# A change to a kernel

A Trainium2 kernel in raw Bass. Each change is traced through the code before it is run; then its result is given, and at the end why.

## The inputs

From the reference program:

~~~python
D_MODEL = 1024
BATCH = 1
SEQ = 256
DEPTH = 2
DEC_BATCH = 1
DEC_SEQ = 256
PAST_LEN = 128
CHUNK = 128
A_GROUPS = 8
A_WIDTH = D_MODEL
A_GROUP_DIM = A_WIDTH // A_GROUPS
B_HEADS = 8
B_HEAD_DIM = D_MODEL // (2 * B_HEADS)
B_WIDTH = B_HEADS * 2 * B_HEAD_DIM
Q_BLOCK = 128
ATTN_SCALE = B_HEAD_DIM ** -0.5
N_BUCKETS = 32
MAX_DIST = 128
D_FF = 2816
CONV_W = 3
EPS = 1e-6
SPLITS = (A_WIDTH, 2 * A_WIDTH, 2 * A_WIDTH + B_WIDTH, 2 * A_WIDTH + 2 * B_WIDTH,
          2 * A_WIDTH + 3 * B_WIDTH, 2 * A_WIDTH + 3 * B_WIDTH + D_MODEL)
IN_COLS = 2 * A_WIDTH + 3 * B_WIDTH + 2 * D_MODEL
kernel_name = "hybrid_sgu_diffattn_encoder"
_drawn_inputs = setup_inputs
def setup_inputs(seed: int = 0) -> dict:
    key = jax.random.key(seed)
    ks = jax.random.split(key, 20)
    f32 = jnp.float32
    nrm = lambda k, shape, scale: jax.random.normal(k, shape, f32) * scale
    return {
        "x_prompt": nrm(ks[0], (BATCH, SEQ, D_MODEL), 1.0),
        "x_sample": nrm(ks[1], (DEC_BATCH, DEC_SEQ, D_MODEL), 1.0),
        "rel_bias": nrm(ks[2], (N_BUCKETS, B_HEADS), 0.5),
        "g_mix": 1.0 + nrm(ks[3], (DEPTH, D_MODEL), 0.02),
        "w_in": nrm(ks[4], (DEPTH, D_MODEL, IN_COLS), D_MODEL ** -0.5),
        "sgu_g": 1.0 + nrm(ks[5], (DEPTH, A_WIDTH), 0.02),
        "sgu_w": nrm(ks[6], (DEPTH, A_GROUPS, CHUNK, CHUNK), 0.5 * CHUNK ** -0.5),
        "sgu_b": 1.0 + nrm(ks[7], (DEPTH, A_GROUPS, CHUNK), 0.1),
        "lam_qk": nrm(ks[8], (DEPTH, 4, B_HEAD_DIM), 0.1),
        "sub_g": 1.0 + nrm(ks[9], (DEPTH, 2 * B_HEAD_DIM), 0.02),
        "w_br": nrm(ks[10], (DEPTH, 2, A_WIDTH, D_MODEL), A_WIDTH ** -0.5),
        "w_out": nrm(ks[11], (DEPTH, D_MODEL, D_MODEL), D_MODEL ** -0.5),
        "g_ffn": 1.0 + nrm(ks[12], (DEPTH, D_MODEL), 0.02),
        "w_up": nrm(ks[13], (DEPTH, D_MODEL, 2 * D_FF), D_MODEL ** -0.5),
        "conv_w": nrm(ks[14], (DEPTH, CONV_W, 2 * D_FF), CONV_W ** -0.5),
        "conv_b": nrm(ks[15], (DEPTH, 2 * D_FF), 0.02),
        "w_down": nrm(ks[16], (DEPTH, D_FF, D_MODEL), D_FF ** -0.5),
        "g_final": 1.0 + nrm(ks[17], (D_MODEL,), 0.02),
    }
def setup_inputs(seed=0):
    import zlib
    import numpy as np
    out = dict(_drawn_inputs(seed))
    spreads = {}
    factors = {'sgu_g': 8.0, 'sub_g': 5.281, 'g_ffn': 3.088, 'conv_b': 2.908, 'g_final': 2.869}
    for name, (base, spread) in spreads.items():
        noise = np.random.default_rng([zlib.crc32(name.encode()), seed]).standard_normal(out[name].shape)
        drawn = base * np.exp(spread * noise) if base else spread * noise
        out[name] = __import__('jax').numpy.asarray(drawn.astype(out[name].dtype))
    for name, factor in factors.items():
        out[name] = (out[name] * factor).astype(out[name].dtype)
    return out
~~~

## The kernel

This version passes the check below. Parts that the changes do not touch are left out, as marked.

~~~python
import math
import numpy as np
import concourse.bass as bass
from concourse import mybir
F32 = mybir.dt.float32
F32R = mybir.dt.float32r
ALU = mybir.AluOpType
ACT = mybir.ActivationFunctionType
AX = mybir.AxisListType
P = 128
D_MODEL = 1024
KT = D_MODEL // P
SEQ = 256
REQS = 2
N = REQS * SEQ
TOK = N // P
DEPTH = 2
HEADS = 8
GROUPS = 8
D_FF = 2816
FT = D_FF // P
CONV_W = 3
EPS = 1e-6
N_BUCKETS = 32
MAX_DIST = 128
ATTN_SCALE = 64 ** -0.5
CW = 256
PAIRS = D_MODEL // CW
FSLOT = D_FF // CW
DCH = [(0, 8), (8, 7), (15, 7)]
COL_U, COL_VA, COL_Q, COL_K, COL_VB, COL_GA, COL_GB = (D_MODEL * i for i in range(7))
S_R = 0
S_U = S_R + 4 * PAIRS
S_M1 = S_U + PAIRS
S_M2 = S_M1 + 2 * PAIRS
S_O = S_M2 + 2 * PAIRS
S_F = S_O + PAIRS
S_D = S_F + 2 * FSLOT
SLOTS = S_D + 3 * PAIRS
HALVES = 2 * SLOTS
EVACS = 2 * S_D + 2 * PAIRS
UNITS = 4 * HEADS
assert SLOTS % 2 == 0
def kd(s):
    s %= SLOTS
    return KD_BESIDE if 4 <= s < S_M1 else KD_FIRST if s < 4 else KD_REST
KD_FIRST, KD_BESIDE, KD_REST = 4, 1, 3
C_CONV = 0
C_NEXT = 4 * 2 * FT
C_FFN = C_NEXT + KT
C_FIRST = C_FFN + KT
C_SUB = C_FIRST + KT
C_ONE = C_SUB + 1
C_LAM = C_ONE + 1
C_SUBS = C_LAM + 1
NPAR = C_SUBS + 1
ROWS2 = C_ONE - P
def lam_init(layer):
    return 0.8 - 0.6 * math.exp(-0.3 * layer)
def bucket_onehot():
    f = np.float32
    half = N_BUCKETS // 2
    exact = half // 2
    rel = np.arange(-(SEQ - 1), SEQ)
    dist = np.abs(rel)
    big = exact + (np.log(np.maximum(dist, 1).astype(f) / f(exact)) / f(math.log(MAX_DIST / exact))
                   * f(half - exact)).astype(np.int32)
    bucket = np.where(rel > 0, half, 0) + np.where(dist < exact, dist, np.minimum(big, half - 1))
    return np.ascontiguousarray((bucket[None, ::-1] == np.arange(N_BUCKETS)[:, None]).astype(f))
def encoder_kernel(nc, x_prompt, x_sample, rel_bias, g_mix, w_in, sgu_g, sgu_w, sgu_b, lam_qk, sub_g,
                   w_br, w_out, g_ffn, w_up, conv_w, conv_b, w_down, g_final, y_prompt, y_sample):
    onehot = nc.inline_tensor(bucket_onehot(), "bucket_onehot")
    x_spill = nc.dram_tensor("x_spill", [P, KT, N], F32, kind="Internal")
    bias_rows = nc.dram_tensor("bias_rows", [HEADS, 2 * SEQ], F32, kind="Internal")
    KB = 1024
    first_byte = -(-nc.sbuf_base // 64) * 64
    def sb(name, at_kb, shape, dt=F32):
        return nc.alloc_sbuf_tensor_at(name, shape, dt, offset=first_byte + int(at_kb * KB))
# ... lines 79 to 85 left out
    def small(name, shape):
        t = nc.alloc_sbuf_tensor_at(name, shape, F32, offset=first_byte + small_at[0])
        small_at[0] += -(-4 * math.prod(shape[1:]) // 32) * 32
        assert small_at[0] <= 87 * KB
        return t
# ... lines 91 to 93 left out
    ones = small("ones", [P, P])
    junk = small("junk", [P, CW])
    rms_col = small("rms_col", [P, TOK])
    eps = small("eps", [P, 1])
# ... lines 98 to 109 left out
    yb_lo = sb("yb_lo", 119, [P, HEADS, N], F32R)
    m_hi = sb("m_hi", 103, [P, KT, N], F32R)
    m_lo = sb("m_lo", 119, [P, KT, N], F32R)
    q_st = [sb(f"q_st{i}", kb, [P, 2, N], F32R) for i, kb in enumerate((163, 131, 151))]
    k_hi = [sb(f"k_hi{i}", kb, [P, 2, N], F32R) for i, kb in enumerate((195, 135, 155))]
    k_lo = [sb(f"k_lo{i}", kb, [P, 2, N], F32R) for i, kb in enumerate((199, 139, 159))]
    qk_f32 = [sb(f"qk_f32_{i}", 115 + 2 * i, [P, N]) for i in range(2)]
    v_tok = [sb(f"v_tok{i}", 143 + 4 * i, [P, TOK, CW]) for i in range(2)]
    x_res = sb("x_res", 135, [P, KT, N])
    u_t = sb("u_t", 151, [P, KT, N])
    bias_t = sb("bias_t", 167, [P, HEADS, 3 * P])
    logit = [sb(f"logit{i}", 179 + 2 * i, [P, 2, SEQ]) for i in range(2)]
# ... lines 122 to 124 left out
    head_sq = sb("head_sq", 191, [P, N])
    head_rms = sb("head_rms", 193, [P, N])
# ... lines 127 to 152 left out
    bias_v = sb("bias_v", 187, [HEADS, 2 * SEQ])
    gain_fin = sb("gain_fin", 199, [P, D_MODEL])
    y_tok = sb("y_tok", 151, [P, TOK, D_MODEL])
    bank = [nc.alloc_psum_tensor(f"bank{i}", [P, 512], F32) for i in range(8)]
    LOGIT, TRANS, HEAD = 4, 6, 7
    def f32(ap):
        return ap.bitcast(F32)
    sem = nc.alloc_semaphore
# ... lines 161 to 174 left out
    par_ok = sem("par_ok")
    qk_hi_ok = sem("qk_hi_ok")
    qk_lo_vector = sem("qk_lo_vector")
    k_lo_pool = sem("k_lo_pool")
    spilled, reloaded = sem("spilled"), sem("reloaded")
    bias_in, sguw_in, sgu_in = sem("bias_in"), sem("sguw_in"), sem("sgu_in")
    sguw_t, sguw_ok = sem("sguw_t"), sem("sguw_ok")
    qk_done, biased, max_ok, exp_ok = sem("qk_done"), sem("biased"), sem("max_ok"), sem("exp_ok")
    recip_ok, wt_ok, map1_ok, attn_ok = sem("recip_ok"), sem("wt_ok"), sem("map1_ok"), sem("attn_ok")
    trans_done, attn_t_ok, pv_done = sem("trans_done"), sem("attn_t_ok"), sem("pv_done")
    head_o_ok, head_sq_ok, head_ss = sem("head_o_ok"), sem("head_sq_ok"), sem("head_ss")
    head_ln_ok, head_rms_ok, head_y_ok = sem("head_ln_ok"), sem("head_rms_ok"), sem("head_y_ok")
# ... lines 187 to 201 left out
    Y_ORDER = range(TOK)
    Y_BANKS = (4, 5, 6, 0, 1)
    PAR_LOADS = 7
    X_BANK = (2, 3, 4, 5, 6, 7, 2, 3)
    KEPT_LATE = (5, 4, 3, 2)
    SETUP_EVACS = KT
    def evac_n(l, e):
        return l * EVACS + (SETUP_EVACS + e + 1)
    def slot_evac(s, half):
        return 2 * s + half
    def down_evac(pair, half):
        return 2 * S_D + 2 * pair + half
    def proj_n(l, s, half, off=0):
        return l * HALVES + off + (2 * s + half + 1)
    def units(i):
        return i // 4, (i // 2) % 2, i % 2
# ... lines 218 to 225 left out
            def load(s, src, off=0, n=8):
                sp.wait_ge(lo_vector, l * SLOTS + off + (s + 1))
                sp.wait_ge(lo_pool, l * SLOTS + off + (s + 1))
                sp.dma_start(raw[s % 2][:, 0:n, :], src).then_inc(raw_in[s % 2], 16)
            def block_of(w, col, kt=(0, 8)):
                v = w[bass.ds(l, 1)].rearrange("a (t p) c -> p (a t) c", p=P)
                return v[:, kt[0]:kt[0] + kt[1], bass.ds(col, CW)]
# ... lines 233 to 289 left out
    def _(pool):
        nc.gpsimd.memset(ident[:, :], 0.0).then_inc(ident_ok, 1)
        pool.wait_ge(ident_ok, 1)
        nc.gpsimd.affine_select(out=ident[:, :], in_=ident[:, :], compare_op=ALU.not_equal, fill=1.0, base=0,
                                pattern=[[-1, P]], channel_multiplier=1).then_inc(ident_ok, 1)
        nc.gpsimd.memset(junk[:, :], 0.0).then_inc(lo_pool, 2)
        def add_squares(norm):
            for m in range(1, KT):
                pool.wait_ge(sq_ok, norm * KT + (m + 1))
                if m == 1:
                    nc.gpsimd.tensor_tensor(sq_sum[:, :], sq[0][:, :], sq[1][:, :], ALU.add).then_inc(sum_ok, 1)
                else:
                    pool.wait_ge(sum_ok, norm * (KT - 1) + (m - 1))
                    nc.gpsimd.tensor_tensor(sq_sum[:, :], sq_sum[:, :], sq[m % 2][:, :], ALU.add)\
                      .then_inc(sum_ok, 1)
                yield m
        pool.wait_ge(hi_split, 2)
        nc.gpsimd.tensor_tensor(w_lo[0][:, kd(0):, :], raw[0][:, kd(0):, :], f32(w_hi[0][:, kd(0):, :]), ALU.subtract)\
          .then_inc(lo_pool, 1)
        with pool.Fori(0, DEPTH) as l:
            def split(s, off=0, n=8):
                p_ = s % 2
                pool.wait_ge(hi_split, 2 * (l * SLOTS + off) + 2 * (s + 1))
                nc.gpsimd.tensor_tensor(w_lo[p_][:, kd(s):n, :], raw[p_][:, kd(s):n, :], f32(w_hi[p_][:, kd(s):n, :]),
                                        ALU.subtract).then_inc(lo_pool, 1)
            def k_parts(p, half):
                t, hi, lo = qk_f32[half], k_hi[(2 * p + half) % 3], k_lo[(2 * p + half) % 3]
                pool.wait_ge(qk_hi_ok, l * 16 + 4 * p + (half + 3))
                for m in range(2):
                    rows = slice(64 * m, 64 * m + 64)
                    nc.gpsimd.tensor_tensor(lo[rows, m, :], t[rows, :], f32(hi[rows, m, :]), ALU.subtract)\
                      .then_inc(k_lo_pool, 1)
                    pool.wait_ge(k_lo_pool, l * 16 + 4 * p + (2 * half + m + 1))
            split(1)
            for p in range(PAIRS):
                split(4 * p + 2)
                k_parts(p, 0)
                split(4 * p + 3)
                k_parts(p, 1)
                split(4 * p + 4)
                split(4 * p + 5)
            split(S_U + 2)
# ... lines 332 to 354 left out
    def _(sc):
        def norm_operands(norm, m, ready, scale):
            sc.wait_ge(evacuated, ready)
            nc.scalar.activation(xg_hi[:, m, :], x_res[:, m, :], ACT.Identity, scale=scale).then_inc(xg_hi_ok, 1)
            if m >= 2:
                sc.wait_ge(sum_ok, norm * (KT - 1) + max(1, m - 2))
            else:
                sc.wait_ge(sum_ok, norm * (KT - 1))
            nc.scalar.activation(sq[m % 2][:, :], x_res[:, m, :], ACT.Square).then_inc(sq_ok, 1)
        def split_slot(l, s, off=0, n=8, free=True):
            sc.wait_ge(raw_in[s % 2], (l * SLOTS + off) * 8 + 16 * (s // 2 + 1))
            if free:
                sc.wait_ge(proj_done, proj_n(l, s - 2, 1, 2 * off))
            nc.scalar.activation(w_hi[s % 2][:, 0:kd(s), :], raw[s % 2][:, 0:kd(s), :], ACT.Copy).then_inc(hi_split, 1)
            nc.scalar.activation(w_hi[s % 2][:, kd(s):n, :], raw[s % 2][:, kd(s):n, :], ACT.Copy).then_inc(hi_split, 1)
        def norm_rms(norm):
            sc.wait_ge(ss_done, norm + 1)
            nc.scalar.activation(ln_buf[:, :], bank[HEAD][:, :], ACT.Ln, scale=1.0 / D_MODEL, bias=eps[:, :])\
              .then_inc(log_ok, 1)
            sc.wait_ge(log_ok, norm + 1)
            nc.scalar.activation(rms[:, :], ln_buf[:, :], ACT.Exp, scale=-0.5).then_inc(rms_ok, 1)
# ... lines 376 to 396 left out
        for m in range(KT):
            sc.wait_ge(setup_t, m + 1 if m < KT - 2 else m + 2)
            nc.scalar.activation(xg_hi[:, m, :], bank[X_BANK[m]][:, :], ACT.Identity,
                                 scale=par_all[:, 0, C_FIRST + m:C_FIRST + m + 1]).then_inc(xg_hi_ok, 1)
            if m == 2:
                split_slot(0, 0, free=False)
# ... lines 403 to 409 left out
        sc.wait_ge(setup_c, 2 * DEPTH + 1)
        nc.scalar.dma_start(bias_rows.ap()[:, 0:2 * SEQ - 1], bias_v[:, 0:2 * SEQ - 1]).then_inc(bias_out, 16)
        with sc.Fori(0, DEPTH) as l:
            def split(s, off=0, n=8, free=True):
                split_slot(l, s, off, n, free)
            def qk_hi(p, o):
                h, t = 2 * p + o % 2, qk_f32[o % 2]
                sc.wait_ge(evacuated, evac_n(l, slot_evac(S_R + 4 * p + o // 2, o % 2)))
                if h >= 3:
                    sc.wait_ge(qk_done, l * UNITS + 4 * (h - 2))
                if (p, o) == (0, 3):
                    sc.wait_ge(spilled, l * 16 + 16)
                for m in range(2):
                    rows, other = slice(64 * m, 64 * m + 64), slice(64 - 64 * m, 128 - 64 * m)
                    dst = (q_st if o < 2 else k_hi)[h % 3]
                    last = nc.scalar.activation(dst[rows, m, :], t[rows, :], ACT.Copy)
                    if o >= 2:
                        last = nc.scalar.activation(dst[other, m, :], t[rows, :], ACT.Copy)
                last.then_inc(qk_hi_ok, 1)
            def exps(r, i):
                a = 8 * r + i
                sc.wait_ge(max_ok, l * UNITS + a + 1)
                for m in range(2):
                    nc.scalar.activation(logit[i % 2][:, m, :], logit[i % 2][:, m, :], ACT.Exp,
                                         bias=neg_max[i % 2][:, m:m + 1],
                                         accum_out=exp_sum[i % 2][:, m:m + 1]).then_inc(exp_ok, 1)
            def turned(r, i):
                a, j, (_h, _r, qt) = 8 * r + i, i // 2, units(i)
                sc.wait_ge(trans_done, l * UNITS + a + 1)
                if 4 * r + j >= 2 and qt == 0:
                    sc.wait_ge(pv_done, l * 16 + 4 * r + j - 1)
                nc.scalar.activation(attn_t[j % 2][:, :, qt * P:(qt + 1) * P],
                                     bank[TRANS][:, 0:2 * P].rearrange("p (k q) -> p k q", k=2), ACT.Copy)\
                  .then_inc(attn_t_ok, 1)
            def head_out(h):
                if h:
                    sc.wait_ge(yb_lo_ok, l * HEADS + h)
                sc.wait_ge(pv_done, l * 16 + 2 * h + 2)
                nc.scalar.activation(head_o[:, :], bank[HEAD][:, :], ACT.Copy).then_inc(head_o_ok, 1)
                sc.wait_ge(head_o_ok, l * HEADS + h + 1)
                nc.scalar.activation(head_sq[:, :], head_o[:, :], ACT.Square).then_inc(head_sq_ok, 1)
            def head_norm(h):
                sc.wait_ge(head_ss, l * HEADS + h + 1)
                nc.scalar.activation(head_rms[:, :], bank[HEAD][:, :], ACT.Ln, scale=1.0 / P, bias=eps[:, :])\
                  .then_inc(head_ln_ok, 1)
                sc.wait_ge(head_ln_ok, l * HEADS + h + 1)
                nc.scalar.activation(head_rms[:, :], head_rms[:, :], ACT.Exp, scale=-0.5).then_inc(head_rms_ok, 1)
            def head_hi(h):
                sc.wait_ge(head_y_ok, l * HEADS + h + 1)
                nc.scalar.activation(yb_hi[:, h, :], head_o[:, :], ACT.Copy).then_inc(yb_hi_ok, 1)
            def va_squares(p, half):
                sc.wait_ge(evacuated, evac_n(l, slot_evac(S_R + 4 * p + 3, half)))
                for t in (2 * half, 2 * half + 1):
                    n = 4 * p + t
                    if n:
                        sc.wait_ge(va_sq_ok, l * 16 + n)
                    nc.scalar.activation(junk[:, :], va[:, p, t, :], ACT.Square,
                                         accum_out=va_sq[:, t, p:p + 1]).then_inc(va_sq_ok, 1)
            def attention_window(r, i):
                if r and i < 2:
                    turned(r - 1, 6 + i)
                if i >= 2:
                    turned(r, i - 2)
                if i + 1 < 8:
                    exps(r, i + 1)
                elif r + 1 < PAIRS:
                    exps(r + 1, 0)
                if i == 6:
                    head_out(2 * r)
                if i == 7:
                    head_norm(2 * r)
                if r and i == 0:
                    head_hi(2 * r - 2)
                if r and i == 3:
                    head_norm(2 * r - 1)
                if r and i == 5:
                    head_hi(2 * r - 1)
            for i in range(8):
                if i % 2 == 0:
                    split(i // 2 + 1, free=i // 2 + 1 >= 2)
# ... lines 490 to 502 left out
            for r in range(PAIRS):
                for i in range(8):
# ... lines 505 to 515 left out
                    if r == PAIRS - 1 and i == 4:
                        sc.wait_ge(va_sum_ok, l + 1)
                        nc.scalar.activation(va_rms[:, :], va_rms[:, :], ACT.Ln, scale=1.0 / D_MODEL,
                                             bias=eps[:, :]).then_inc(va_ln_ok, 1)
                        sc.wait_ge(va_ln_ok, l + 1)
                        nc.scalar.activation(va_rms[:, :], va_rms[:, :], ACT.Exp, scale=-0.5)\
                          .then_inc(va_rms_ok, 1)
            def sigmoid(s, off, half):
                sc.wait_ge(evacuated, evac_n(l, slot_evac(s, half)) + 2 * off)
                nc.scalar.activation(gate[half][:, :], gate[half][:, :], ACT.Sigmoid).then_inc(gate_ok, 1)
            def gating_hi(j, half):
                sc.wait_ge(mix_y_ok, l * 8 + j * 2 + (half + 1))
                nc.scalar.activation(ya_hi[:, bass.ds(2 * j + half, 1), :].rearrange("p a n -> p (a n)"),
                                     mix[half][:, :], ACT.Copy).then_inc(ya_hi_ok, 1)
            split(S_M1 + 1)
            turned(PAIRS - 1, 6)
            head_hi(HEADS - 2)
            turned(PAIRS - 1, 7)
# ... lines 534 to 562 left out
            def conv_centre(ab, i, half):
                sc.wait_ge(evacuated, evac_n(l, slot_evac(S_F + ab, half)) + 4 * i)
                if (ab, half) == (0, 0):
                    sc.wait_ge(conv_par_ok, l * FSLOT + i + 1)
                nc.scalar.activation(conv[half][:, :, :], up[half][:, :, :], ACT.Identity,
                                     bias=conv_par[:, 3, ab, half:half + 1],
                                     scale=conv_par[:, 1, ab, half:half + 1]).then_inc(conv1_ok, 1)
# ... lines 570 to 585 left out
            def gated_hi(i, half):
                sc.wait_ge(gated_ok, (l * FSLOT + i) * 2 + (half + 1))
                nc.scalar.activation(g_hi[:, bass.ds(2 * i + half, 1), :].rearrange("p a n -> p (a n)")
                                     if not isinstance(i, int) else g_hi[:, 2 * i + half, :],
                                     gated[half][:, :], ACT.Copy).then_inc(g_hi_ok, 1)
# ... lines 591 to 611 left out
    def _(ve):
# ... lines 613 to 615 left out
        def take_parameters(l):
            for b in range(2):
                ve.wait_ge(par_t, 2 * l + b + 1)
                n = P if b == 0 else ROWS2
                nc.vector.tensor_copy(par_all[:, l, b * P:b * P + n], bank[b][:, 0:n])\
                  .then_inc(setup_c, 1)
        take_parameters(0)
        def split_x(norm, m, ready, gain):
            ve.wait_ge(evacuated, ready)
            ve.wait_ge(xg_hi_ok, norm * KT + (m + 1))
            nc.vector.scalar_tensor_tensor(xg_lo[:, m, :], x_res[:, m, :], gain, f32(xg_hi[:, m, :]),
                                           ALU.mult, ALU.subtract).then_inc(xg_lo_ok, 1)
        def keep_x(m):
            return nc.vector.tensor_copy(x_res[:, m, :], bank[X_BANK[m]][:, :])
# ... lines 630 to 672 left out
        with ve.Fori(0, DEPTH) as l:
# ... lines 674 to 677 left out
            def split(s, off=0):
                p_ = s % 2
                ve.wait_ge(hi_split, 2 * (l * SLOTS + off) + (2 * s + 1))
                nc.vector.tensor_tensor(w_lo[p_][:, 0:kd(s), :], raw[p_][:, 0:kd(s), :], f32(w_hi[p_][:, 0:kd(s), :]),
                                        ALU.subtract).then_inc(lo_vector, 1)
            def qk_lo(p, o):
                h, t = 2 * p + o % 2, qk_f32[o % 2]
                hi, lo = ((q_st, q_st) if o < 2 else (k_hi, k_lo))
                ve.wait_ge(qk_hi_ok, l * 16 + 4 * p + (o + 1))
                for m in range(2):
                    rows, other = slice(64 * m, 64 * m + 64), slice(64 - 64 * m, 128 - 64 * m)
                    last = nc.vector.tensor_tensor(lo[h % 3][other, m, :], t[rows, :], f32(hi[h % 3][rows, m, :]),
                                                   ALU.subtract)
                last.then_inc(qk_lo_vector, 1)
            def per_token(ap, t, n):
                return rms_col[:, t:t + 2].unsqueeze(2).to_broadcast([P, 2, n])
            def evac_round(p, n, half):
                s = S_R + 4 * p + n
                b = bank[2 * (s % 2) + half]
                ve.wait_ge(proj_done, proj_n(l, s, half))
                if n < 2:
                    if n == 0 and p == 0 and half == 0:
                        ve.wait_ge(rms_ok, 2 * l + 1)
                    if n or p:
                        ve.wait_ge(qk_lo_vector, l * 16 + 4 * p + (2 * n + half - 1))
                    if n == 0 and p:
                        ve.wait_ge(k_lo_pool, l * 16 + 4 * p + (2 * half - 2))
                    nc.vector.tensor_tensor(qk_f32[half][:, :], b[:, :], rms[:, :], ALU.mult).then_inc(evacuated, 1)
                else:
                    t = 2 * half
                    if n == 2 and p == 0 and half == 0:
                        ve.wait_ge(rms_col_ok, l + 1)
                        ve.wait_ge(spilled, l * 16 + 16)
                    if n == 2 and p >= 2 and half == 0:
                        ve.wait_ge(pv_done, l * 16 + 4 * (p - 1))
                    dst = v_tok[p % 2][:, t:t + 2, :] if n == 2 else va[:, p, t:t + 2, :]
                    nc.vector.tensor_tensor(dst, b[:, :].rearrange("p (t c) -> p t c", t=2),
                                            per_token(rms_col, t, CW), ALU.mult).then_inc(evacuated, 1)
            def softmax_in(r, i):
                a, (hh, _r, qt) = 8 * r + i, units(i)
                if a == 0:
                    ve.wait_ge(bias_in, l * 16 + 16)
                ve.wait_ge(qk_done, l * UNITS + a + 1)
                head = 2 * r + hh
                last = 3 * P - 1 - (P - qt * P)
                rel = bias_t[:, head:head + 1, last:last - SEQ if last >= SEQ else None:-1].to_broadcast([P, 2, SEQ])
                nc.vector.scalar_tensor_tensor(
                    logit[i % 2][:, :, :], bank[LOGIT + i % 2][:, :].rearrange("p (m k) -> p m k", m=2),
                    ATTN_SCALE, rel, ALU.mult, ALU.add).then_inc(biased, 1)
                ve.wait_ge(biased, l * UNITS + a + 1)
                nc.vector.tensor_reduce(neg_max[i % 2][:, :], logit[i % 2][:, :, :], AX.X, ALU.max, negate=True)\
                  .then_inc(max_ok, 1)
            def softmax_out(r, i):
                a = 8 * r + i
                ve.wait_ge(exp_ok, l * 2 * UNITS + 2 * a + 2)
                nc.vector.reciprocal(map_wt[i % 2][:, :], exp_sum[i % 2][:, :]).then_inc(recip_ok, 1)
                ve.wait_ge(recip_ok, l * UNITS + a + 1)
                nc.vector.tensor_tensor(map_wt[i % 2][:, :], map_wt[i % 2][:, :], par[:, C_ONE:C_LAM + 1], ALU.mult)\
                  .then_inc(wt_ok, 1)
                ve.wait_ge(wt_ok, l * UNITS + a + 1)
                if a >= 2:
                    ve.wait_ge(trans_done, l * UNITS + a - 1)
                nc.vector.tensor_scalar(attn[i % 2][:, :], logit[i % 2][:, 1, :], map_wt[i % 2][:, 1:2], None,
                                        ALU.mult).then_inc(map1_ok, 1)
                ve.wait_ge(map1_ok, l * UNITS + a + 1)
                nc.vector.scalar_tensor_tensor(attn[i % 2][:, :], logit[i % 2][:, 0, :], map_wt[i % 2][:, 0:1],
                                               attn[i % 2][:, :], ALU.mult, ALU.add).then_inc(attn_ok, 1)
            def head_y_(h):
                if h:
                    ve.wait_ge(yb_lo_ok, l * HEADS + h)
                ve.wait_ge(head_rms_ok, l * HEADS + h + 1)
                nc.vector.scalar_tensor_tensor(head_o[:, :], head_o[:, :], par[:, C_SUBS:C_SUBS + 1],
                                               head_rms[:, :], ALU.mult, ALU.mult).then_inc(head_y_ok, 1)
            def head_lo(h):
                ve.wait_ge(yb_hi_ok, l * HEADS + h + 1)
                nc.vector.tensor_tensor(yb_lo[:, h, :], head_o[:, :], f32(yb_hi[:, h, :]), ALU.subtract)\
                  .then_inc(yb_lo_ok, 1)
# ... lines 755 to 765 left out
            for r in range(PAIRS):
                if r == 0:
                    softmax_in(0, 0)
                for i in range(8):
# ... lines 770 to 773 left out
                        softmax_in(r, i + 1)
                    elif r + 1 < PAIRS:
                        softmax_in(r + 1, 0)
                    if i == 7:
                        head_y_(2 * r)
                    if r and i == 0:
                        head_lo(2 * r - 2)
                    if r and i == 4:
                        head_y_(2 * r - 1)
                    if r and i == 5:
# ... lines 784 to 793 left out
                    if r == PAIRS - 1 and i == 3:
                        ve.wait_ge(va_sq_ok, l * 16 + 16)
                        nc.vector.tensor_reduce(va_rms[:, :], va_sq[:, :, :], AX.X, ALU.add).then_inc(va_sum_ok, 1)
            head_lo(HEADS - 2)
            def spatial_gating(j, last_head=False):
                def tile(t, half):
                    return t[:, bass.ds(2 * j + half, 1), :].rearrange("p a n -> p (a n)")
                ve.wait_ge(va_rms_ok, l + 1)
                ve.wait_ge(sgu_in, l * 32 + 32)
                for t in range(TOK):
                    nc.vector.scalar_tensor_tensor(
                        va_n[:, t, :], va[:, bass.ds(j, 1), t, :].rearrange("p a c -> p (a c)"), va_rms[:, t:t + 1],
                        gain_b[:, bass.ds(j * CW, CW)], ALU.mult, ALU.mult).then_inc(va_n_ok, 1)
                split(S_M1 + 1, off=2 * j)
                for half in range(2):
                    ve.wait_ge(evacuated, evac_n(l, slot_evac(S_M1 - 1, half)) + 4 * j)
                    ve.wait_ge(proj_done, proj_n(l, S_M1, half, 4 * j))
                    nc.vector.tensor_tensor(gate[half][:, :], bank[half][:, :], rms[:, :], ALU.mult)\
                      .then_inc(evacuated, 1)
                if last_head:
                    head_y_(HEADS - 1)
                    head_lo(HEADS - 1)
                split(S_M1 + 2, off=2 * j)
                for half in range(2):
                    ve.wait_ge(mixed, l * 8 + 2 * j + (half + 1))
                    nc.vector.tensor_tensor(
                        mix[half][:, :].rearrange("p (n t) -> p n t", n=TOK),
                        bank[LOGIT + half][:, :].rearrange("p (n t) -> p n t", n=TOK),
                        sbias_b[:, bass.ds(2 * j + half, 1), :].to_broadcast([P, TOK, P]), ALU.add)\
                      .then_inc(mix_b_ok, 1)
                for half in range(2):
                    ve.wait_ge(mix_b_ok, l * 8 + 2 * j + (half + 1))
                    nc.vector.tensor_tensor(mix[half][:, :], mix[half][:, :], tile(u_t, half), ALU.mult)\
                      .then_inc(mix_y_ok, 1)
                for half in range(2):
                    ve.wait_ge(ya_hi_ok, l * 8 + 2 * j + (half + 1))
                    nc.vector.tensor_tensor(tile(ya_lo, half), mix[half][:, :], f32(tile(ya_hi, half)), ALU.subtract)\
                      .then_inc(ya_lo_ok, 1)
                for half in range(2):
                    ve.wait_ge(proj_done, proj_n(l, S_M1 + 1, half, 4 * j))
                    ve.wait_ge(gate_ok, l * 16 + 2 * j + (half + 1))
                    nc.vector.tensor_tensor(tile(half_m, half), bank[2 + half][:, :], gate[half][:, :], ALU.mult)\
                      .then_inc(evacuated, 1)
# ... lines 837 to 840 left out
                def tile(t, half):
                    return t[:, bass.ds(2 * j + half, 1), :].rearrange("p a n -> p (a n)")
# ... lines 843 to 876 left out
                def count(ab, half):
                    return (l * FSLOT + i) * 4 + 2 * ab + half + 1
                def evacuate(ab, half):
                    if ab:
                        ve.wait_ge(conv2_ok, count(ab, half) - 2)
                    ve.wait_ge(proj_done, proj_n(l, S_F + ab, half, 4 * i))
                    nc.vector.tensor_tensor(up[half][:, :, :].rearrange("p r n -> p (r n)"), bank[2 * ab + half][:, :],
                                            rms[:, :], ALU.mult).then_inc(evacuated, 1)
# ... lines 885 to 914 left out
            def gated_lo(i, half):
                def tile(t):
                    return t[:, 2 * i + half, :] if isinstance(i, int) else \
                        t[:, bass.ds(2 * i + half, 1), :].rearrange("p a n -> p (a n)")
                ve.wait_ge(g_hi_ok, (l * FSLOT + i) * 2 + (half + 1))
                nc.vector.tensor_tensor(tile(g_lo), gated[half][:, :], f32(tile(g_hi)), ALU.subtract)\
                  .then_inc(g_lo_ok, 1)
# ... lines 922 to 948 left out
    def _(pe):
        pe.wait_ge(ident_ok, 2)
        pe.wait_ge(consts, 2)
        def turn_parameters(l):
            pe.wait_ge(par_in[l], 16 * PAR_LOADS)
            for b in range(2):
                n = P if b == 0 else ROWS2
                nc.tensor.transpose(bank[b][:, 0:n], par_rows[0:n, l, b, :], ident[0:n, 0:n])\
                  .then_inc(par_t, 1)
        def turn_x(t, m):
            return nc.tensor.transpose(bank[X_BANK[m]][:, t * P:(t + 1) * P], x_tok[:, t, m * P:(m + 1) * P], ident[:, :])
# ... lines 960 to 980 left out
        with pe.Fori(0, DEPTH) as l:
            def split_ready(s, off=0):
                pe.wait_ge(lo_vector, l * SLOTS + off + (s + 3))
            def split_ready_rest(s, off=0):
                pe.wait_ge(lo_pool, l * SLOTS + off + (s + 3))
# ... lines 986 to 998 left out
            def bank_free(s, half, off=0):
                if s >= 2:
                    pe.wait_ge(evacuated, evac_n(l, slot_evac(s - 2, half)) + 2 * off)
                else:
                    pe.wait_ge(evacuated, evac_n(l, 2 * s + half - 4))
            def feature_half(s, half, x_hi, x_lo, off=0, before_k=None):
                w = s % 2
                if half == 0:
                    split_ready(s, off)
                bank_free(s, half, off)
                product(bank[2 * w + half][:, :], s, half, x_hi, x_lo, KT, before_k=before_k,
                        k_pool=(lambda: split_ready_rest(s, off)) if half == 0 else None).then_inc(proj_done, 1)
            def token_half(s, half):
# ... lines 1012 to 1015 left out
                for a in range(2):
                    t = slice((2 * half + a) * P, (2 * half + a + 1) * P)
                    out = bank[2 * w + half][:, a * CW:(a + 1) * CW]
                    for k in range(KT):
# ... lines 1020 to 1023 left out
                        mm = nc.tensor.matmul(out, xg_hi[:, k, t], w_lo[w][:, k, :], start=False, stop=k == KT - 1)
                mm.then_inc(proj_done, 1)
            def sum_partitions(norm):
                pe.wait_ge(sum_ok, (norm + 1) * (KT - 1))
                nc.tensor.matmul(bank[HEAD][:, :], ones[:, :], sq_sum[:, :], start=True, stop=True).then_inc(ss_done, 1)
            def logits(r, i):
                a, (hh, req, qt) = 8 * r + i, units(i)
                h = (2 * r + hh) % 3
                if i == 0:
                    pe.wait_ge(qk_lo_vector, l * 16 + 4 * r + 4)
                    pe.wait_ge(k_lo_pool, l * 16 + 4 * r + 4)
                    if r == 0:
                        pe.wait_ge(sguw_ok, l * 2 + 2)
                if a >= 2:
                    pe.wait_ge(biased, l * UNITS + a - 1)
                q0 = req * SEQ + qt * P
                for m in range(2):
                    for k_part in (k_hi, k_lo):
                        mm = nc.tensor.matmul(bank[LOGIT + i % 2][:, m * SEQ:(m + 1) * SEQ], q_st[h][:, m, q0:q0 + P],
                                              k_part[h][:, m, req * SEQ:(req + 1) * SEQ],
                                              start=k_part is k_hi, stop=k_part is k_lo)
                mm.then_inc(qk_done, 1)
            def turn(r, i):
                a = 8 * r + i
                pe.wait_ge(attn_ok, l * UNITS + a + 1)
                if a:
                    pe.wait_ge(attn_t_ok, l * UNITS + a)
                for kt in range(2):
                    mm = nc.tensor.transpose(bank[TRANS][:, kt * P:(kt + 1) * P], attn[i % 2][:, kt * P:(kt + 1) * P],
                                             ident[:, :])
                mm.then_inc(trans_done, 1)
            def values(r, j):
                hh, req, st, n = j // 2, j % 2, r % 2, 4 * r + j
                pe.wait_ge(attn_t_ok, l * UNITS + 2 * n + 2)
                if j == 0:
                    pe.wait_ge(evacuated, evac_n(l, slot_evac(S_R + 4 * r + 2, 1)))
                if req == 0 and n:
                    pe.wait_ge(head_ln_ok, l * HEADS + n // 2)
                for kt in range(2):
                    mm = nc.tensor.matmul(bank[HEAD][:, req * SEQ:(req + 1) * SEQ],
                                          v_tok[st][:, 2 * req + kt, hh * P:(hh + 1) * P], attn_t[j % 2][:, kt, :],
                                          start=kt == 0, stop=kt == 1)
                mm.then_inc(pv_done, 1)
            def head_sum(h):
                pe.wait_ge(head_sq_ok, l * HEADS + h + 1)
                nc.tensor.matmul(bank[HEAD][:, :], ones[:, :], head_sq[:, :], start=True, stop=True).then_inc(head_ss, 1)
            def x_ready(norm):
                return lambda k: pe.wait_ge(xg_lo_ok, norm * KT + (k + 1))
            for n in range(4):
                for half in range(2):
# ... lines 1074 to 1081 left out
                    if n == 1 and half == 0:
                        pe.wait_ge(rms_ok, 2 * l + 1)
                        for t in range(TOK):
                            mm = nc.tensor.transpose(bank[HEAD][:, t * P:(t + 1) * P], rms[:, t * P:(t + 1) * P], ident[:, :])
                        mm.then_inc(rms_t, 1)
                    if n == 2 and half == 0:
                        pe.wait_ge(sguw_in, l * 16 + 16)
                        for g in range(GROUPS):
                            mm = nc.tensor.transpose(bank[LOGIT + g // 4][:, (g % 4) * P:(g % 4 + 1) * P], sgu_raw[:, g, :],
                                                     ident[:, :])
                            if g % 4 == 3:
                                mm.then_inc(sguw_t, 1)
            pe.wait_ge(rms_col_ok, l + 1)
            logits(0, 0)
            logits(0, 1)
            for r in range(PAIRS):
                for i in range(8):
# ... lines 1099 to 1109 left out
                        values(r, (i - 3) // 2)
                    if i == 1 and r:
                        values(r - 1, 3)
                    if i == 2 and r:
                        head_sum(2 * r - 1)
                    if i == 6:
                        head_sum(2 * r)
                    if i + 2 < 8:
                        logits(r, i + 2)
                    elif r + 1 < PAIRS:
                        logits(r + 1, i - 6)
            def mixing(j):
                pe.wait_ge(va_n_ok, l * 16 + 4 * j + 4)
                for half in range(2):
                    for n in range(TOK):
                        mm = nc.tensor.matmul(bank[LOGIT + half][:, n * P:(n + 1) * P], va_n[:, n, half * P:(half + 1) * P],
                                              sgu_t[:, bass.ds(2 * j + half, 1), :].rearrange("p a t -> p (a t)"),
                                              start=True, stop=True)
                    mm.then_inc(mixed, 1)
            feature_half(S_M1, 0, xg_hi, xg_lo)
            turn(PAIRS - 1, 7)
            feature_half(S_M1, 1, xg_hi, xg_lo)
            values(PAIRS - 1, 3)
            mixing(0)
            head_sum(HEADS - 1)
            feature_half(S_M1 + 1, 0, yb_hi, yb_lo,
                         before_k=lambda k: pe.wait_ge(yb_lo_ok, l * HEADS + (k + 1)))
            feature_half(S_M1 + 1, 1, yb_hi, yb_lo)
            with pe.Fori(1, PAIRS) as j:
# ... lines 1139 to 1149 left out
            for half in range(2):
                feature_half(S_O, half, m_hi, m_lo,
                             before_k=(lambda k: pe.wait_ge(m_lo_ok, l * 8 + (k + 1))) if half == 0 else None)
            for half in range(2):
                feature_half(S_O + 1, half, m_hi, m_lo)
# ... lines 1155 to 1197 left out
_INS = ["x_prompt", "x_sample", "rel_bias", "g_mix", "w_in", "sgu_g", "sgu_w", "sgu_b", "lam_qk", "sub_g",
        "w_br", "w_out", "g_ffn", "w_up", "conv_w", "conv_b", "w_down", "g_final"]
_OUTS = [((1, SEQ, D_MODEL), "float32"), ((1, SEQ, D_MODEL), "float32")]
def kernel(**inputs):
# ... lines 1202 to 1205 left out
    for name in _INS:
        a = np.ascontiguousarray(inputs[name])
        arrays[f"in_{name}"] = a
        args.append(nc.dram_tensor(f"in_{name}", a.shape, mybir.dt.from_np(a.dtype), kind="ExternalInput").ap())
    for i, (shape, dtype) in enumerate(_OUTS):
        args.append(nc.dram_tensor(f"out_{i}", shape, mybir.dt.from_np(np.dtype(dtype)), kind="ExternalOutput").ap())
# ... lines 1212 to 1215 left out
~~~

## The check

Each version is built for the chip and then run in the instruction-level simulator with its race detector on. The run must end, and the outputs must be finite and agree with the reference within bounds. A version can fail by a data race, a semaphore race, a deadlock, NaN or inf, wrong values, a read of memory that it has not written, or a refusal by the build. The simulator fills memory that was never written with NaN and refuses most reads of bytes that still belong to an earlier tile. The race detector takes semaphore waits and drains, with what follows from them, as order. Queue order serves between TensorE's matmuls and transposes, except in the row-tile case below; on another engine it does not order a compute instruction's write after an earlier compute instruction's read, whatever the distance. It also counts as data races, when nothing orders them, two engines on one PSUM bank and 32-partition quadrant, reads included; two matmuls from different row tiles of one tiling mode into one bank and quadrant; and two Pool instructions in which different Q7 cores both read or both write the same 16 partitions, the cores being counted from each operand's start partition. A wait on an engine's compute instruction covers its earlier compute instructions. Most reads of SBUF or PSUM bytes last written under another tensor's name are refused, padding included.

## Change 1, to the kernel above

~~~diff
--- before.py
+++ after.py
@@ -110,9 +110,10 @@
     yb_lo = sb("yb_lo", 119, [P, HEADS, N], F32R)
     m_hi = sb("m_hi", 103, [P, KT, N], F32R)
     m_lo = sb("m_lo", 119, [P, KT, N], F32R)
-    q_st = [sb(f"q_st{i}", kb, [P, 2, N], F32R) for i, kb in enumerate((163, 131, 151))]
-    k_hi = [sb(f"k_hi{i}", kb, [P, 2, N], F32R) for i, kb in enumerate((195, 135, 155))]
-    k_lo = [sb(f"k_lo{i}", kb, [P, 2, N], F32R) for i, kb in enumerate((199, 139, 159))]
+    q_hi = [sb(f"q_hi{i}", kb, [P, N], F32R) for i, kb in enumerate((163, 131, 151))]
+    q_lo = [sb(f"q_lo{i}", kb, [P, N], F32R) for i, kb in enumerate((165, 133, 153))]
+    k_hi = [sb(f"k_hi{i}", kb, [P, N], F32R) for i, kb in enumerate((195, 135, 155))]
+    k_lo = [sb(f"k_lo{i}", kb, [P, N], F32R) for i, kb in enumerate((197, 137, 157))]
     qk_f32 = [sb(f"qk_f32_{i}", 115 + 2 * i, [P, N]) for i in range(2)]
     v_tok = [sb(f"v_tok{i}", 143 + 4 * i, [P, TOK, CW]) for i in range(2)]
     x_res = sb("x_res", 135, [P, KT, N])
@@ -153,7 +154,10 @@
     bias_v = sb("bias_v", 187, [HEADS, 2 * SEQ])
     gain_fin = sb("gain_fin", 199, [P, D_MODEL])
     y_tok = sb("y_tok", 151, [P, TOK, D_MODEL])
-    bank = [nc.alloc_psum_tensor(f"bank{i}", [P, 512], F32) for i in range(8)]
+    bank = [nc.alloc_psum_tensor(f"bank{i}", [P, 512], F32) for i in range(4)]
+    map_banks = nc.alloc_psum_tensor("map_banks", [P, 2, 512], F32)
+    bank += [map_banks[:, m, :] for m in range(2)]
+    bank += [nc.alloc_psum_tensor(f"bank{i}", [P, 512], F32) for i in (6, 7)]
     LOGIT, TRANS, HEAD = 4, 6, 7
     def f32(ap):
         return ap.bitcast(F32)
@@ -175,7 +179,6 @@
     par_ok = sem("par_ok")
     qk_hi_ok = sem("qk_hi_ok")
     qk_lo_vector = sem("qk_lo_vector")
-    k_lo_pool = sem("k_lo_pool")
     spilled, reloaded = sem("spilled"), sem("reloaded")
     bias_in, sguw_in, sgu_in = sem("bias_in"), sem("sguw_in"), sem("sgu_in")
     sguw_t, sguw_ok = sem("sguw_t"), sem("sguw_ok")
@@ -312,20 +315,10 @@
                 pool.wait_ge(hi_split, 2 * (l * SLOTS + off) + 2 * (s + 1))
                 nc.gpsimd.tensor_tensor(w_lo[p_][:, kd(s):n, :], raw[p_][:, kd(s):n, :], f32(w_hi[p_][:, kd(s):n, :]),
                                         ALU.subtract).then_inc(lo_pool, 1)
-            def k_parts(p, half):
-                t, hi, lo = qk_f32[half], k_hi[(2 * p + half) % 3], k_lo[(2 * p + half) % 3]
-                pool.wait_ge(qk_hi_ok, l * 16 + 4 * p + (half + 3))
-                for m in range(2):
-                    rows = slice(64 * m, 64 * m + 64)
-                    nc.gpsimd.tensor_tensor(lo[rows, m, :], t[rows, :], f32(hi[rows, m, :]), ALU.subtract)\
-                      .then_inc(k_lo_pool, 1)
-                    pool.wait_ge(k_lo_pool, l * 16 + 4 * p + (2 * half + m + 1))
             split(1)
             for p in range(PAIRS):
                 split(4 * p + 2)
-                k_parts(p, 0)
                 split(4 * p + 3)
-                k_parts(p, 1)
                 split(4 * p + 4)
                 split(4 * p + 5)
             split(S_U + 2)
@@ -419,13 +412,8 @@
                     sc.wait_ge(qk_done, l * UNITS + 4 * (h - 2))
                 if (p, o) == (0, 3):
                     sc.wait_ge(spilled, l * 16 + 16)
-                for m in range(2):
-                    rows, other = slice(64 * m, 64 * m + 64), slice(64 - 64 * m, 128 - 64 * m)
-                    dst = (q_st if o < 2 else k_hi)[h % 3]
-                    last = nc.scalar.activation(dst[rows, m, :], t[rows, :], ACT.Copy)
-                    if o >= 2:
-                        last = nc.scalar.activation(dst[other, m, :], t[rows, :], ACT.Copy)
-                last.then_inc(qk_hi_ok, 1)
+                dst = (q_hi if o < 2 else k_hi)[h % 3]
+                nc.scalar.activation(dst[:, :], t[:, :], ACT.Copy).then_inc(qk_hi_ok, 1)
             def exps(r, i):
                 a = 8 * r + i
                 sc.wait_ge(max_ok, l * UNITS + a + 1)
@@ -450,7 +438,9 @@
                 nc.scalar.activation(head_sq[:, :], head_o[:, :], ACT.Square).then_inc(head_sq_ok, 1)
             def head_norm(h):
                 sc.wait_ge(head_ss, l * HEADS + h + 1)
-                nc.scalar.activation(head_rms[:, :], bank[HEAD][:, :], ACT.Ln, scale=1.0 / P, bias=eps[:, :])\
+                sc.wait_ge(biased, l * UNITS + min(4 * h + 10, UNITS))
+                nc.scalar.activation(head_rms[:, :].rearrange("p (r n) -> p r n", r=REQS), map_banks[:, :, SEQ:2 * SEQ],
+                                     ACT.Ln, scale=1.0 / P, bias=eps[:, :])\
                   .then_inc(head_ln_ok, 1)
                 sc.wait_ge(head_ln_ok, l * HEADS + h + 1)
                 nc.scalar.activation(head_rms[:, :], head_rms[:, :], ACT.Exp, scale=-0.5).then_inc(head_rms_ok, 1)
@@ -470,20 +460,20 @@
                     turned(r - 1, 6 + i)
                 if i >= 2:
                     turned(r, i - 2)
+                if r and i == 0:
+                    head_norm(2 * r - 2)
+                if r and i == 4:
+                    head_norm(2 * r - 1)
                 if i + 1 < 8:
                     exps(r, i + 1)
                 elif r + 1 < PAIRS:
                     exps(r + 1, 0)
+                if r and i == 1:
+                    head_hi(2 * r - 2)
+                if r and i == 5:
+                    head_hi(2 * r - 1)
                 if i == 6:
                     head_out(2 * r)
-                if i == 7:
-                    head_norm(2 * r)
-                if r and i == 0:
-                    head_hi(2 * r - 2)
-                if r and i == 3:
-                    head_norm(2 * r - 1)
-                if r and i == 5:
-                    head_hi(2 * r - 1)
             for i in range(8):
                 if i % 2 == 0:
                     split(i // 2 + 1, free=i // 2 + 1 >= 2)
@@ -527,6 +517,7 @@
                 sc.wait_ge(mix_y_ok, l * 8 + j * 2 + (half + 1))
                 nc.scalar.activation(ya_hi[:, bass.ds(2 * j + half, 1), :].rearrange("p a n -> p (a n)"),
                                      mix[half][:, :], ACT.Copy).then_inc(ya_hi_ok, 1)
+            head_norm(HEADS - 2)
             split(S_M1 + 1)
             turned(PAIRS - 1, 6)
             head_hi(HEADS - 2)
@@ -682,13 +673,10 @@
                                         ALU.subtract).then_inc(lo_vector, 1)
             def qk_lo(p, o):
                 h, t = 2 * p + o % 2, qk_f32[o % 2]
-                hi, lo = ((q_st, q_st) if o < 2 else (k_hi, k_lo))
+                hi, lo = ((q_hi, q_lo) if o < 2 else (k_hi, k_lo))
                 ve.wait_ge(qk_hi_ok, l * 16 + 4 * p + (o + 1))
-                for m in range(2):
-                    rows, other = slice(64 * m, 64 * m + 64), slice(64 - 64 * m, 128 - 64 * m)
-                    last = nc.vector.tensor_tensor(lo[h % 3][other, m, :], t[rows, :], f32(hi[h % 3][rows, m, :]),
-                                                   ALU.subtract)
-                last.then_inc(qk_lo_vector, 1)
+                nc.vector.tensor_tensor(lo[h % 3][:, :], t[:, :], f32(hi[h % 3][:, :]), ALU.subtract)\
+                  .then_inc(qk_lo_vector, 1)
             def per_token(ap, t, n):
                 return rms_col[:, t:t + 2].unsqueeze(2).to_broadcast([P, 2, n])
             def evac_round(p, n, half):
@@ -700,8 +688,6 @@
                         ve.wait_ge(rms_ok, 2 * l + 1)
                     if n or p:
                         ve.wait_ge(qk_lo_vector, l * 16 + 4 * p + (2 * n + half - 1))
-                    if n == 0 and p:
-                        ve.wait_ge(k_lo_pool, l * 16 + 4 * p + (2 * half - 2))
                     nc.vector.tensor_tensor(qk_f32[half][:, :], b[:, :], rms[:, :], ALU.mult).then_inc(evacuated, 1)
                 else:
                     t = 2 * half
@@ -722,7 +708,7 @@
                 last = 3 * P - 1 - (P - qt * P)
                 rel = bias_t[:, head:head + 1, last:last - SEQ if last >= SEQ else None:-1].to_broadcast([P, 2, SEQ])
                 nc.vector.scalar_tensor_tensor(
-                    logit[i % 2][:, :, :], bank[LOGIT + i % 2][:, :].rearrange("p (m k) -> p m k", m=2),
+                    logit[i % 2][:, :, :], map_banks[:, :, 0:SEQ],
                     ATTN_SCALE, rel, ALU.mult, ALU.add).then_inc(biased, 1)
                 ve.wait_ge(biased, l * UNITS + a + 1)
                 nc.vector.tensor_reduce(neg_max[i % 2][:, :], logit[i % 2][:, :, :], AX.X, ALU.max, negate=True)\
@@ -774,9 +760,9 @@
                         softmax_in(r, i + 1)
                     elif r + 1 < PAIRS:
                         softmax_in(r + 1, 0)
-                    if i == 7:
-                        head_y_(2 * r)
                     if r and i == 0:
+                        head_y_(2 * r - 2)
+                    if r and i == 1:
                         head_lo(2 * r - 2)
                     if r and i == 4:
                         head_y_(2 * r - 1)
@@ -794,6 +780,7 @@
                     if r == PAIRS - 1 and i == 3:
                         ve.wait_ge(va_sq_ok, l * 16 + 16)
                         nc.vector.tensor_reduce(va_rms[:, :], va_sq[:, :, :], AX.X, ALU.add).then_inc(va_sum_ok, 1)
+            head_y_(HEADS - 2)
             head_lo(HEADS - 2)
             def spatial_gating(j, last_head=False):
                 def tile(t, half):
@@ -1031,17 +1018,19 @@
                 h = (2 * r + hh) % 3
                 if i == 0:
                     pe.wait_ge(qk_lo_vector, l * 16 + 4 * r + 4)
-                    pe.wait_ge(k_lo_pool, l * 16 + 4 * r + 4)
                     if r == 0:
                         pe.wait_ge(sguw_ok, l * 2 + 2)
-                if a >= 2:
-                    pe.wait_ge(biased, l * UNITS + a - 1)
+                if a:
+                    pe.wait_ge(biased, l * UNITS + a)
+                if a >= 11 and a % 4 == 3:
+                    pe.wait_ge(head_ln_ok, l * HEADS + (a - 7) // 4)
                 q0 = req * SEQ + qt * P
-                for m in range(2):
-                    for k_part in (k_hi, k_lo):
-                        mm = nc.tensor.matmul(bank[LOGIT + i % 2][:, m * SEQ:(m + 1) * SEQ], q_st[h][:, m, q0:q0 + P],
-                                              k_part[h][:, m, req * SEQ:(req + 1) * SEQ],
-                                              start=k_part is k_hi, stop=k_part is k_lo)
+                for n, (q_part, k_part) in enumerate(((q_hi, k_hi), (q_lo, k_hi), (q_hi, k_lo))):
+                    for m in range(2):
+                        rows = slice(64 * m, 64 * m + 64)
+                        mm = nc.tensor.matmul(map_banks[:, m, 0:SEQ],
+                                              q_part[h][rows, q0:q0 + P], k_part[h][rows, req * SEQ:(req + 1) * SEQ],
+                                              start=n == 0, stop=n == 2)
                 mm.then_inc(qk_done, 1)
             def turn(r, i):
                 a = 8 * r + i
@@ -1058,7 +1047,7 @@
                 if j == 0:
                     pe.wait_ge(evacuated, evac_n(l, slot_evac(S_R + 4 * r + 2, 1)))
                 if req == 0 and n:
-                    pe.wait_ge(head_ln_ok, l * HEADS + n // 2)
+                    pe.wait_ge(head_o_ok, l * HEADS + n // 2)
                 for kt in range(2):
                     mm = nc.tensor.matmul(bank[HEAD][:, req * SEQ:(req + 1) * SEQ],
                                           v_tok[st][:, 2 * req + kt, hh * P:(hh + 1) * P], attn_t[j % 2][:, kt, :],
@@ -1066,7 +1055,11 @@
                 mm.then_inc(pv_done, 1)
             def head_sum(h):
                 pe.wait_ge(head_sq_ok, l * HEADS + h + 1)
-                nc.tensor.matmul(bank[HEAD][:, :], ones[:, :], head_sq[:, :], start=True, stop=True).then_inc(head_ss, 1)
+                pe.wait_ge(biased, l * UNITS + min(4 * h + 10, UNITS))
+                for req in range(REQS):
+                    mm = nc.tensor.matmul(map_banks[:, req, SEQ:2 * SEQ], ones[:, :], head_sq[:, req * SEQ:(req + 1) * SEQ],
+                                          start=True, stop=True)
+                mm.then_inc(head_ss, 1)
             def x_ready(norm):
                 return lambda k: pe.wait_ge(xg_lo_ok, norm * KT + (k + 1))
             for n in range(4):
@@ -1110,9 +1103,9 @@
                         values(r, (i - 3) // 2)
                     if i == 1 and r:
                         values(r - 1, 3)
-                    if i == 2 and r:
+                    if i == 3 and r:
                         head_sum(2 * r - 1)
-                    if i == 6:
+                    if i == 7:
                         head_sum(2 * r)
                     if i + 2 < 8:
                         logits(r, i + 2)
@@ -1120,6 +1113,8 @@
                         logits(r + 1, i - 6)
             def mixing(j):
                 pe.wait_ge(va_n_ok, l * 16 + 4 * j + 4)
+                if isinstance(j, int):
+                    pe.wait_ge(head_ln_ok, l * HEADS + HEADS)
                 for half in range(2):
                     for n in range(TOK):
                         mm = nc.tensor.matmul(bank[LOGIT + half][:, n * P:(n + 1) * P], va_n[:, n, half * P:(half + 1) * P],
@@ -1130,8 +1125,8 @@
             turn(PAIRS - 1, 7)
             feature_half(S_M1, 1, xg_hi, xg_lo)
             values(PAIRS - 1, 3)
+            head_sum(HEADS - 1)
             mixing(0)
-            head_sum(HEADS - 1)
             feature_half(S_M1 + 1, 0, yb_hi, yb_lo,
                          before_k=lambda k: pe.wait_ge(yb_lo_ok, l * HEADS + (k + 1)))
             feature_half(S_M1 + 1, 1, yb_hi, yb_lo)
~~~

### Trace

1. The diff in order:
   - SBUF: `q_st` becomes `q_hi` and `q_lo`. `k_hi`/`k_lo` shrink to `[P, N]`, and `k_lo` moves to 197, 137 and 157 KB.
   - PSUM: banks 4 and 5 become one tensor `map_banks` `[P, 2, 512]`; `bank[4]` and `bank[5]` are views of it.
   - Semaphore `k_lo_pool` goes, with Pool's `k_parts`.
   - ScalarE `qk_hi`: one full copy replaces the half copies.
   - ScalarE `head_norm`: reads `map_banks[:, :, SEQ:2*SEQ]`, gains a wait on `biased`, and moves to windows 0 and 4 and past the loop. `head_hi` moves too.
   - VectorE `qk_lo`: one full subtract. `evac_round` loses a wait. `softmax_in` reads columns 0:256 of both banks. `head_y_` and `head_lo` move.
   - TensorE `logits`: six 64-row matmuls, with new waits on `biased` and `head_ln_ok`. `values` waits on `head_o_ok`. `head_sum` writes columns 256:512 of banks 4 and 5 after a wait on `biased`, and moves to i == 3 and i == 7. `mixing(0)` gains a wait and follows the last `head_sum`.

2. SBUF places. A `[P, 512]` fp32 tile takes 2 KB. `q_hi0` is 163–165, `q_lo0` 165–167, `bias_t` starts at 167. Head slot 1 occupies 131–139 and slot 2 occupies 151–159, each in 2 KB pieces. All of this lies inside the former 4 KB tiles, so no new bytes are taken. Each of the four names is written over all 128 partitions, `*_hi` by ScalarE and `*_lo` by VectorE, before `logits` reads it behind `qk_lo_vector` at 4r+4.

3. Removed `k_lo_pool` waits. Does the `qk_f32` buffer still have its readers finished before reuse? For p=1, n=0, half=0 the remaining wait is `qk_lo_vector >= 4 + 0 + 0 - 1 = 3`, which covers o=0, 1, 2; o=2 is the last reader of `qk_f32[0]`. For half=1 the value is 4, covering o=3. Each `qk_lo` follows `qk_hi_ok` for the same o, so the ScalarE reader is covered too. Pool no longer touches the buffer. Closed by that wait.

4. Reuse of q/k slots by head h+3. `qk_hi` keeps `qk_done >= 4*(h-2)` for h >= 3; at h=3 that is 4, so units 0–3 (head 0) are finished. VectorE writes the `lo` tiles after that `qk_hi_ok`. Closed.

5. Row tiles in `logits`. Map m=0 uses rows 0–63 and writes bank 4; m=1 uses rows 64–127 and writes bank 5. The two row tiles therefore never share a bank. In each bank the flags over n are start, neither, stop. The Trainium skill's PSUM page says a `first_mm` clears bits over the whole bank and not data, so columns 256:512 keep their values, and no group in those columns stays open across it, as each `head_sum` matmul both starts and stops. Splits: hi·hi + lo·hi + hi·lo gives the same product as the stacked layout. Closed.

6. Operands. VectorE and ScalarE each read one PSUM tensor spanning two banks; the advanced details page of the Trainium skill says one instruction may read several PSUM banks. Shapes agree: `logit` is `[P, 2, 256]`, and the rearranged `head_rms` is `[P, 2, 256]`. The logits output is 256 columns inside one bank. No refusal shows.

7. Bank 4/5 order in the early units. `logits` unit a waits `biased >= a`, meaning `softmax_in(a-1)` has read both banks; `softmax_in(a)` waits `qk_done >= a+1`. For a=0 there is the wait `sguw_ok >= 2` on the earlier transposes in both banks. TensorE and VectorE alternate strictly through unit 8.

8. `values` on HEAD. In r=0, i=7, `values(0, 2)` has n=2 and req=0, so it waits `head_o_ok >= 1`. ScalarE's `head_out(0)` in window 6 supplies it after copying the bank out, with no dependence on `head_sum`. Its `pv_done >= 2` comes from j=0 and j=1, at i=3 and i=5. Closed.

9. `head_sum` by hand, layer 0. Its new wait is `pe.wait_ge(biased, l * UNITS + min(4 * h + 10, UNITS))`. For h=0 the value is 10. Which logits has TensorE issued by then? Before the loop: units 0 and 1. At i=0 to 5, `logits(r, i + 2)` gives units 2 to 7. At i=6, `logits(r + 1, i - 6)` gives `logits(1, 0)`, unit 8. At i=7 the printed order is `values`, then `if i == 7: head_sum(2 * r)`, then the logits branch, which would issue `logits(1, 1)`, unit 9.

10. What can `biased` reach? Only `softmax_in` is printed raising it, once per unit; `softmax_in(a)` leaves a+1. Could an extra increment in an omitted line lift it? The passing version's bank reuse test was `biased >= a - 1` for the reader of unit a-2, which is exact with one increment per unit, so the count has no spare. With units 0–8 issued, `qk_done` reaches 9. `softmax_in(1, 1)`, unit 9, waits `qk_done >= 10`. So `biased` stops at 9.

11. The cycle: TensorE at `head_sum(0)` needs `biased >= 10`; that needs `softmax_in` of unit 9; that needs `logits` of unit 9; and that stands behind `head_sum(0)` in TensorE's own program. No engine can break it. VectorE then stalls in `softmax_in(1, 1)`, and ScalarE at `head_norm(0)`, on `head_ss`.

12. Is this peculiar to h=0? For odd heads, `head_sum(2r-1)` at i=3 waits for 4(2r-1)+10 = 8r+6, while the last unit issued at i=2 is 8r+4, so `biased` is at most 8r+5. That is the same shortfall of one. For h=6, `min(34, 32)` gives 32; at r=3, i=7 all units through 31 have been issued at i=5, so that one could be met. For h=7 likewise, after the loop. Only the capped heads work.

13. Remaining places. `head_norm(0)` also waits for 10, and `logits` unit 10 itself waits only `biased >= 10`; the `head_ln_ok` wait first stands at unit 11. So unit 10's TensorE write and the Ln read of banks 4/5 would lack an order between them. That is a possible bank conflict, but it lies past the stall. `mixing(0)` waits `head_ln_ok >= 8` with `head_sum(7)` now ahead of it, so that move is consistent.

14. Weighing. Up to TensorE's window r=0, i=7 in the first layer, the printed accesses are ordered, and no refusal or unwritten read appears. The wait for 10 against a maximum of 9 holds on every schedule, and it comes before the possible conflict of step 13. The omitted window lines (1099–1109) would have to issue unit 9 themselves to change this, which the printed branch already does exactly once. The forecast is that the run stops with TensorE, VectorE and ScalarE waiting on one another.

Verdict before the run: it deadlocks (chance of passing: 4 in 100).

### Result

The version deadlocked.

~~~text
DeadlockException: Deadlock detected!
simulate(): machine quiescent with 16 timeline(s) still parked — deadlock:
  Core 0: PE waits for DVE, DVE waits for PE.
  The program has branches, so an instruction said to be still to come may never run.
  Core 0: PE is stuck at I-4966 (Matmult, kernel.py:1060): biased (Sem129) is 9 and must be >= 10. DVE I-2431 (TensorScalarPtr, kernel.py:710) adds 1 on each pass of its loop, and DVE is stuck in that loop at I-2654; 31 more instructions would add to it.
  Core 0: DVE is stuck at I-2654 (TensorScalarPtr, kernel.py:710): qk_done (Sem128) is 9 and must be >= 10. PE I-4514 (Matmult, kernel.py:1031) adds 1 on each pass of its loop, and PE is stuck in that loop at I-4966; 31 more instructions would add to it.
  Core 0: ACT is stuck at I-1234 (RegisterAlu, just before kernel.py:442): head_ss (Sem141) is 0 and must be >= 1. PE I-4967 (Matmult, kernel.py:1060) would add 1, but comes 1 instruction after I-4966, where PE is stuck; 7 more instructions
~~~

## Trying a fix

Steps 9–11 found it: `biased` 9 against 10 in `head_sum(0)`, `qk_done` 9 against 10 in `softmax_in`; ACT's cut entry awaits `head_ss`. The repair must count only issued units, 4h+9, and hold unit 4h+9 for `head_ln_ok`, mending step 12's odd heads and step 13's conflict.

~~~diff
--- before.py
+++ after.py
@@ -439,5 +439,5 @@
             def head_norm(h):
                 sc.wait_ge(head_ss, l * HEADS + h + 1)
-                sc.wait_ge(biased, l * UNITS + min(4 * h + 10, UNITS))
+                sc.wait_ge(biased, l * UNITS + min(4 * h + 9, UNITS))
                 nc.scalar.activation(head_rms[:, :].rearrange("p (r n) -> p r n", r=REQS), map_banks[:, :, SEQ:2 * SEQ],
                                      ACT.Ln, scale=1.0 / P, bias=eps[:, :])\
@@ -1023,6 +1023,6 @@
                 if a:
                     pe.wait_ge(biased, l * UNITS + a)
-                if a >= 11 and a % 4 == 3:
-                    pe.wait_ge(head_ln_ok, l * HEADS + (a - 7) // 4)
+                if a >= 9 and a % 4 == 1:
+                    pe.wait_ge(head_ln_ok, l * HEADS + (a - 5) // 4)
                 q0 = req * SEQ + qt * P
                 for n, (q_part, k_part) in enumerate(((q_hi, k_hi), (q_lo, k_hi), (q_hi, k_lo))):
@@ -1056,5 +1056,5 @@
             def head_sum(h):
                 pe.wait_ge(head_sq_ok, l * HEADS + h + 1)
-                pe.wait_ge(biased, l * UNITS + min(4 * h + 10, UNITS))
+                pe.wait_ge(biased, l * UNITS + min(4 * h + 9, UNITS))
                 for req in range(REQS):
                     mm = nc.tensor.matmul(map_banks[:, req, SEQ:2 * SEQ], ones[:, :], head_sq[:, req * SEQ:(req + 1) * SEQ],
~~~

Unit 4h+8 is already issued, so 4h+9 is reachable for both parities. Units 9, 13 to 29 then wait for `head_ln_ok` 1 to 6, which orders the Ln read before the next logits write. ScalarE reached `head_norm(0)` in the stalled run, so that new wait closes no cycle there. For odd heads the left-out windows likely behave alike; a later race hidden by the stall remains the main risk. Chance of passing: 83 in 100.

The patched version passed the check.

The run confirms that the patched version ends, with no race and outputs within bounds; it was not run on a chip. The patch cures the fault: the counts waited for are within reach, and the logits of unit 4h+9, for heads 0 to 5, now wait for the Ln read of the banks that they write. "must" before the diff is too strong: `head_sum` placed after the logits branch could also have reached 10. "likely" was a guess at left-out windows. Heads 6 and 7 have no unit 4h+8; their wait stays capped at 32. No hunk ran alone.

## Why change 1 failed

The deciding rule is code arithmetic: a wait cannot depend on a later instruction of its own engine. Before the change `head_sum` wrote HEAD and held no wait on `biased`. A chip would hang too; the Trainium skill's page on hangs lists unsatisfiable semaphore waits as a cause.

The trace in hindsight. Steps 9 to 12 decided it, and they hold. Step 5 has one false sentence: the stacked layout also summed lo·lo, because `q_st` held hi and lo rows and `k_lo` was filled on all 128 partitions, so the three products of the new `logits` are not the same product. The dropped term has no part in the deadlock, and the patched version, which drops it too, stayed within the bounds.

The result settles step 10's doubt about extra increments of `biased`. Steps 8 and 14 rested in part on left-out window lines, and the stall at `head_sum(0)` agrees with them. Step 14 counts ScalarE among engines that wait on one another; the messages close the circle between TensorE and VectorE alone, and ScalarE only waits behind it for `head_ss`.

The second fault in step 13, unit 10's write beside the Ln read, lay past the stall and was not reached in the failing version. The patched version lacks it: unit 9 waits for `head_ln_ok`, and unit 10 follows unit 9 on TensorE.

To carry over. When a wait on a consumer's counter is added between an engine's own instructions, count how many producing units that engine has issued at that exact place in its program, and compare the highest count they allow with the value waited for.
